# A change to a kernel

A Trainium2 kernel in Tile for eight cores. Each change is traced through the code before it is run; then its result is given, and at the end why.

## The inputs

From the reference program:

~~~python
D_MODEL = 1024
BATCH = 1
SEQ = 512
DEPTH = 2
D_MIX = D_MODEL
SB_HEAD_DIM = 64
SB_HEADS = (D_MIX // 2) // SB_HEAD_DIM
SB_WIDTH = SB_HEADS * SB_HEAD_DIM
SB_BLOCK = 128
GLA_HEADS = 4
GLA_DV = (D_MIX // 2) // GLA_HEADS
GLA_DK = GLA_DV // 2
GLA_K_WIDTH = GLA_HEADS * GLA_DK
GLA_V_WIDTH = GLA_HEADS * GLA_DV
GLA_RANK = 16
GLA_GATE_NORM = 16.0
GLA_CHUNK = 64
D_IN_PROJ = 3 * SB_WIDTH + 2 * GLA_K_WIDTH + 2 * GLA_V_WIDTH + GLA_RANK
N_GROUPS = 4
EXPERTS_PER_GROUP = 8
TOP_K_IN_GROUP = 2
D_EXPERT = 256
N_MOD = 6
EPS = 1e-6
kernel_name = "hybrid_sb_gla_hmoe_adaln"
_drawn_inputs = setup_float32
def setup_float32(seed: int = 0) -> dict:
    key = jax.random.key(0)
    ks = jax.random.split(key, 20)
    f32 = jnp.float32
    nrm = lambda k, shape, s: jax.random.normal(k, shape, f32) * s
    L, D = DEPTH, D_MODEL
    return {
        "x": nrm(ks[0], (BATCH, SEQ, D), 1.0),
        "c": nrm(ks[1], (BATCH, D), 1.0),
        "w_ada": nrm(ks[2], (L, D, N_MOD * D), 0.5 * D ** -0.5),
        "b_ada": nrm(ks[3], (L, N_MOD * D), 0.02),
        "norm_mix": 1.0 + nrm(ks[4], (L, D), 0.02),
        "norm_ffn": 1.0 + nrm(ks[5], (L, D), 0.02),
        "w_in": nrm(ks[6], (L, D, D_IN_PROJ), D ** -0.5),
        "w_gk2": nrm(ks[7], (L, GLA_RANK, GLA_K_WIDTH), GLA_RANK ** -0.5),
        "b_gk": 2.0 + nrm(ks[8], (L, GLA_K_WIDTH), 0.1),
        "q_gain": 1.0 + nrm(ks[9], (L, SB_HEAD_DIM), 0.02),
        "k_gain": 1.0 + nrm(ks[10], (L, SB_HEAD_DIM), 0.02),
        "gla_gain": 1.0 + nrm(ks[11], (L, GLA_DV), 0.02),
        "w_out": nrm(ks[12], (L, D_MIX, D), D_MIX ** -0.5),
        "w_router_grp": nrm(ks[13], (L, D, N_GROUPS), D ** -0.5),
        "b_router_grp": nrm(ks[14], (L, N_GROUPS), 0.01),
        "w_router_exp": nrm(ks[15], (L, D, N_GROUPS * EXPERTS_PER_GROUP), D ** -0.5),
        "b_router_exp": nrm(ks[16], (L, N_GROUPS * EXPERTS_PER_GROUP), 0.01),
        "w_gate": nrm(ks[17], (L, N_GROUPS, EXPERTS_PER_GROUP, D, D_EXPERT), D ** -0.5),
        "w_up": nrm(ks[18], (L, N_GROUPS, EXPERTS_PER_GROUP, D, D_EXPERT), D ** -0.5),
        "w_down": nrm(ks[19], (L, N_GROUPS, EXPERTS_PER_GROUP, D_EXPERT, D), D_EXPERT ** -0.5),
    }
def setup_float32(seed=0):
    import zlib
    import numpy as np
    out = dict(_drawn_inputs(seed))
    spreads = {}
    factors = {'norm_mix': 4.057,
     'norm_ffn': 3.149,
     'b_gk': 3.142,
     'q_gain': 8.0,
     'k_gain': 7.466,
     'gla_gain': 7.547,
     'b_router_grp': 5.635,
     'b_router_exp': 4.292}
    for name, (base, spread) in spreads.items():
        noise = np.random.default_rng([zlib.crc32(name.encode()), seed]).standard_normal(out[name].shape)
        drawn = base * np.exp(spread * noise) if base else spread * noise
        out[name] = __import__('jax').numpy.asarray(drawn.astype(out[name].dtype))
    for name, factor in factors.items():
        out[name] = (out[name] * factor).astype(out[name].dtype)
    return out
def setup_inputs():
    return {k: jnp.asarray(v).astype(jnp.bfloat16) for k, v in setup_float32(0).items()}
~~~

## The kernel

This version passes the check below. Parts that the changes do not touch are left out, as marked.

~~~python
import numpy as np
from concourse import mybir, bass
from concourse.kernels.custom_comms.mesh import (
    tile_mesh_allgather_device,
    tile_mesh_alltoall_device,
)
F32 = mybir.dt.float32
F16 = mybir.dt.float16
BF = mybir.dt.bfloat16
I32 = mybir.dt.int32
ACT = mybir.ActivationFunctionType
OP = mybir.AluOpType
AX = mybir.AxisListType
GROUPS = [list(range(8))]
# ... lines 15 to 27 left out
def _tables():
    i = np.arange(128)
    a, b = i[:, None], i[None, :]
    same = (a // 64) == (b // 64)
    parts = {
        "ident": (a == b) * 1.0,
# ... lines 34 to 51 left out
def kernel(tc, ins, outs):
    nc = tc.nc
    ve, te, gp, sy = nc.vector, nc.tensor, nc.gpsimd, nc.sync
# ... lines 55 to 58 left out
    ) as pp, tc.manual_schedule(
        engines={mybir.EngineType.PE, mybir.EngineType.Activation, mybir.EngineType.DVE}
    ):
        def ps(dt=F32):
            n = 512 if dt == F32 else 1024
            return pp.tile([128, n], dt, name="ps", tag="ps")
        def after(later, earlier, sync=True):
            cls = mybir.DependencyClass.Sync if sync else mybir.DependencyClass.NoSync
            tc.add_manual_dep(
                later.ins, earlier.ins.name, mybir.DependencyInfo(cls, mybir.DependencyReason.DATA), reason="gate"
            )
        sc = nc.scalar
        act_set = sc.preload_act_table_set
        def warm(n, dep=None):
            p = ps()
            for i in range(n):
# ... lines 75 to 90 stand in the diff
        pv = ve.partition_id()
        act_set("natural_log_exp_and_others")
        wz = pool.tile([128, 512], F16, name="wz")
        ve.memset(wz[:], 0.0)
        cb = pool.tile([128, 1], BF, name="cb")
        sy.dma_start(out=cb[:], in_=ins["c"][0].rearrange("(p o) -> p o", o=1))
        wa = [pool.tile([128, 6144], BF, name=f"wa{l}", tag=f"tW{l}") for l in range(2)]
        sy.dma_start(out=wa[0][:, 0:2048], in_=ins["w_ada"][0][:, 0:2048])
        tab = pool.tile([128, tab_np.shape[1]], F16, name="tab")
        sy.dma_start(out=tab[:, 0:128], in_=table[:, 0:128])
        T = {k: tab[:, o : o + n] for k, (o, n) in off.items()}
        xb = pool.tile([128, 4, 1024], BF, name="xb", tag="tC")
        xr = ins["x"][0].rearrange("(t p) d -> p t d", p=128)
        for t in range(4):
            sy.dma_start(out=xb[:, t], in_=xr[:, t])
        vecs = pool.tile([128, 128], BF, name="vecs")
# ... lines 107 to 118 left out
        gqk = [pool.tile([128, 2, 64], BF, name=f"gqk{l}") for l in range(2)]
        small = [pool.tile([128, 68], BF, name=f"small{l}") for l in range(2)]
        wrf = [pool.tile([128, 8, 36], BF, name=f"wrf{l}") for l in range(2)]
        brr = [pool.tile([1, 36], BF, name=f"brr{l}") for l in range(2)]
        def load_win(l):
            wi[l] = pool.tile([128, 8, 528], BF, name=f"wi{l}", tag="wi")
# ... lines 125 to 138 left out
            for k0 in (0, 4):
                for o, s, n in cols:
                    kk = slice(k0, k0 + 4)
# ... lines 142 to 163 left out
        def load_wout(l):
            wo[l] = pool.tile([128, 8, 128], BF, name=f"wo{l}", tag="wo")
# ... lines 166 to 170 left out
        def load_exp(l, gate=None):
            wgu[l] = pool.tile([128, 4, 8, 512], BF, name=f"wgu{l}", tag="wgu")
            wd[l] = pool.tile([128, 4, 2, 1024], BF, name=f"wd{l}", tag="wd")
# ... lines 174 to 188 left out
        gp.tensor_copy(idf[:], T["ident"])
        idb = pool.tile([128, 128], BF, name="idb")
        gp.tensor_copy(idb[:], T["ident"])
        tricf = pool.tile([128, 258], F32, name="tricf")
        gp.tensor_copy(tricf[:, 0:128], T["tric"])
        gp.tensor_copy(tricf[:, 128:256], T["suffc"])
        gp.tensor_copy(tricf[:, 256:258], T["chunk"])
# ... lines 196 to 199 left out
        def rsqrt(out, in_, n, tmp):
            ve.tensor_scalar(tmp, in_, 1.0 / n, EPS, op0=OP.mult, op1=OP.add)
# ... lines 202 to 206 left out
        ve.tensor_scalar(csg[:, 0:1], csg[:, 0:1], 1.0, None, op0=OP.add)
# ... lines 208 to 214 left out
        def gemv(name, jobs, dsts):
            n = len(jobs)
            p = ps()
            for i, (l, j) in enumerate(jobs):
# ... lines 219 to 223 left out
            def send():
                ve.tensor_reduce(
                    mp[:], p[:, 0 : 2 * n].rearrange("p (n t) -> p n t", t=2), axis=AX.X, op=OP.add
                )
                tile_mesh_allgather_device(tc, mg[:], mp[:], "R p f -> S p R f", replica_groups=GROUPS)
            def finish():
                ms = pool.tile([128, n], F32, name=f"ms{name}")
                got = ve.tensor_reduce(ms[:], mg[:].rearrange("p r f -> p f r"), axis=AX.X, op=OP.add)
                o = 0
                for l, j0, j1 in dsts:
                    w = j1 - j0
                    ve.tensor_tensor(mods[:, l, j0:j1], ms[:, o : o + w], vT2[:, l, j0:j1], op=OP.add)
                    o += w
                return got
            return send, finish
        sendA, finA = gemv("A", [(0, j) for j in range(16)], [(0, 0, 16)])
        sendA()
        pvv = ps(BF)
        te.transpose(pvv[:, 0:128], vecs[:], idb[:])
        ve.tensor_copy(vT[:], pvv[:, 0:128])
        xTb = pool.tile([128, 8, 512], BF, name="xTb", tag="wd")
# ... lines 245 to 248 left out
        for t in range(4):
            p = ps(BF)
            for k in range(8):
                te.transpose(p[:, k * 128 : (k + 1) * 128], xb[:, t, k * 128 : (k + 1) * 128], idb[:])
            pxs.append(p)
        for ts in ((0, 1), (2, 3)):
            for t in ts:
                if t < 2:
                    sqj = wk.tile([128, 1024], BF, name="sqj", tag="f2k", bufs=2)
                    sc.activation(sqj[:], xb[:, t], ACT.Square, accum_out=ss0[:, t : t + 1])
            for t in ts:
                (ve.tensor_copy if t % 2 == 0 else sc.copy)(
# ... lines 261 to 266 left out
        def fullgain(dst, l, sc_chunk, nrm):
            ve.scalar_tensor_tensor(
# ... lines 269 to 272 left out
                op0=OP.add,
# ... lines 274 to 276 left out
        after(sy.dma_start(out=wa[0][:, 2048:6144], in_=ins["w_ada"][0][:, 2048:6144]), gotA)
# ... lines 278 to 295 left out
        def shift_copy(sr):
            s16 = wk.tile([2, 2, 528], F16, name="sr")
            cp = ve.tensor_copy if not srn else sc.copy
# ... lines 299 to 302 left out
            sr0s.append(s16)
            srn.append(1)
        def shift_bcast():
            s16 = sr0s.pop()
            pb_, pc = ps(), ps()
            for i in range(2):
                te.matmul(pb_[:], ones16[0:2, :], s16[:, i, 0:512], start=i == 0, stop=i == 1)
            for i in range(2):
                te.matmul(pc[:, 0:16], ones16[0:2, :], s16[:, i, 512:528], start=i == 0, stop=i == 1)
            sc.copy(shw[:, 0:512], pb_[:])
            sc.copy(shw[:, 512:528], pc[:, 0:16])
# ... lines 314 to 319 left out
        for l in range(2):
            g_ = pool.tile([128, 64], F32, name=f"ggb{l}")
            ggb.append(g_)
# ... lines 323 to 332 left out
        def evac1(t, pb, plr, rs):
            ve.scalar_tensor_tensor(
                p1[:, t, 0:512], pb[t][:], rs[:, t : t + 1], shw[:, 0:512], op0=OP.mult, op1=OP.add
# ... lines 336 to 338 left out
            for h in range(2):
                sc.activation(
                    sqk[:],
                    p1[:, t, h * 64 : h * 64 + 64],
                    ACT.Square,
# ... lines 344 to 348 left out
        def evac_lr(plr, rs):
            for t in range(4):
                ve.scalar_tensor_tensor(
                    lrf[:, t],
                    plr[:, t * 16 : t * 16 + 16],
                    rs[:, t : t + 1],
                    shw[:, 512:528],
                    op0=OP.mult,
                    op1=OP.add,
# ... lines 358 to 361 left out
        hhi = pool.tile([128, 8, 512], F16, name="hhi", tag="tA")
# ... lines 363 to 368 left out
        xT = pool.tile([128, 512], F32, name="xT")
        ve.tensor_copy(xT[:].unsqueeze(1), xTb[:, bass.ds(pv, 1), :])
        for t in (2, 3):
            sqj = wk.tile([128, 1024], BF, name="sqj", tag="f2k", bufs=2)
            sc.activation(sqj[:], xb[:, t], ACT.Square, accum_out=ss0[:, t : t + 1])
# ... lines 374 to 376 left out
        def proj0(k, t):
            for i, h in enumerate((hhi, hlo)):
# ... lines 379 to 393 left out
        shift_bcast()
# ... lines 395 to 402 left out
        own = pool.tile([128, 2, 6], F32, name="own")
        ownG = pool.tile([128, 2, 2], F32, name="ownG")
        cst = pool.tile([128, 2, 36], F32, name="cst")
        wrof = pool.tile([128, 2, 36], BF, name="wrof")
        idb1 = pool.tile([128, 1], BF, name="idb1")
        gp.memset(idb1[:], 1.0)
        sf2 = pool.tile([128, 2, 8, 2], F16, name="sf2")
        def router_const(l):
# ... lines 411 to 421 left out
            sc.copy(cst[:, l], p[:, 0:36])
        def mods_send():
            send, finB[0] = gemv(
# ... lines 425 to 428 left out
            return send
        def mods_finish():
            finB[0]()
            fullgain(Gm, 1, 1, 48)
            for l in range(2):
                fullgain(Gf, l, 4, 56)
            for l in range(2):
                ve.tensor_copy(
                    own[:, l, :].unsqueeze(2),
                    mods[:, l].rearrange("p (c d) -> p c d", c=6)[:, :, bass.ds(pv, 1)],
                )
                ve.tensor_copy(ownG[:, l, 0:1], Gm[:, l, bass.ds(pv, 1)])
                ve.tensor_copy(ownG[:, l, 1:2], Gf[:, l, bass.ds(pv, 1)])
            for l in range(2):
                ve.tensor_copy(wrof[:, l], wrf[l][:, bass.ds(pv, 1), :].rearrange("p a b -> p (a b)"))
                ve.tensor_copy(sf2[:, l, :, 0], mods[:, l, 24:32])
                ve.tensor_tensor(sf2[:, l, :, 1], mods[:, l, 24:32], sf2[:, l, :, 0], op=OP.subtract)
            load_win(1)
            load_small(1)
        def overflow(l, h, cnt, posm, cmb, rs, rT, ysend):
            with tc.If(cnt > CAP, preferred_fallthrough_block=False):
                iot = wk.tile([128, CAP], F16, name="iot")
                ve.tensor_copy(iot[:], T["iota"])
                with tc.For_i(1, 512 // CAP, 1):
                    ve.tensor_scalar(iot[:], iot[:], float(CAP), None, op0=OP.add)
                    with tc.For_i(0, 4, 1) as e:
                        oh = wk.tile([128, 4, CAP], F16, name="ohx", tag="az", bufs=3)
                        ve.tensor_tensor(
                            oh[:],
                            iot[:].unsqueeze(1).to_broadcast([128, 4, CAP]),
                            posm[:]
                            .rearrange("p (t e) -> p t e", t=4)[:, :, bass.ds(e, 1)]
                            .to_broadcast([128, 4, CAP]),
                            op=OP.is_equal,
                        )
                        pw = wk.tile([128, 4, CAP], F16, name="pwx", tag="az", bufs=3)
                        ve.tensor_tensor(
                            pw[:], oh[:], cmb[:, :, bass.ds(e, 1)].to_broadcast([128, 4, CAP]), op=OP.mult
                        )
                        ve.tensor_tensor(
                            oh[:], oh[:], rs[:].unsqueeze(2).to_broadcast([128, 4, CAP]), op=OP.mult
                        )
                        xs = wk.tile([64, 1024], F16, name="xs", tag="qdT")
                        for n in range(2):
                            p = ps()
                            for t in range(4):
                                te.matmul(
                                    p[0:64, :],
                                    oh[:, t],
                                    rT[:, 4 * n : 4 * n + 4, t * 128 : (t + 1) * 128],
                                    start=t == 0,
                                    stop=t == 3,
                                )
                            sc.copy(xs[:, n * 512 : (n + 1) * 512], p[0:64, :])
                        p = ps(F16)
                        for k in range(8):
                            te.transpose(
                                p[:, k * 64 : (k + 1) * 64], xs[:, k * 128 : (k + 1) * 128], T["ident"][0:64, 0:64]
                            )
                        xg = wk.tile([128, 8, CAP], F16, name="xgx", tag="az", bufs=3)
                        ve.tensor_tensor(
                            xg[:],
                            p[:, 0:512].rearrange("p (k s) -> p k s", k=8),
                            mods[:, l, 24:32].unsqueeze(2).to_broadcast([128, 8, CAP]),
                            op=OP.add,
                        )
                        p = ps()
                        for k in range(8):
                            te.matmul(
                                p[0:64, :],
                                xg[:, k],
                                wgu[l][:, bass.ds(e, 1), k].rearrange("p a n -> p (a n)"),
                                start=k == 0,
                                stop=k == 7,
                            )
                        si = wk.tile([64, 256], F32, name="six", tag="si", bufs=2)
                        sc.activation(si[:], p[0:64, 0:256], ACT.Silu)
                        act = wk.tile([64, 256], F16, name="actx", tag="act", bufs=2)
                        ve.tensor_tensor(act[:], si[:], p[0:64, 256:512], op=OP.mult)
                        p = ps(F16)
                        for f in range(2):
                            te.transpose(
                                p[:, f * 64 : (f + 1) * 64], act[:, f * 128 : (f + 1) * 128], T["ident"][0:64, 0:64]
                            )
                        aT = wk.tile([128, 2, 64], F16, name="aTx", tag="aT", bufs=2)
                        ve.tensor_copy(aT[:].rearrange("p f s -> p (f s)"), p[:, 0:128])
                        yc = wk.tile([64, 1024], F16, name="ycx", tag="kiT")
                        for n in range(2):
                            p = ps()
                            for f in range(2):
                                te.matmul(
                                    p[0:64, :],
                                    aT[:, f],
                                    wd[l][:, bass.ds(e, 1), f, n * 512 : (n + 1) * 512].rearrange(
                                        "p a n -> p (a n)"
                                    ),
                                    start=f == 0,
                                    stop=f == 1,
                                )
                            sc.copy(yc[:, n * 512 : (n + 1) * 512], p[0:64, :])
                        p = ps(F16)
                        for t in range(4):
                            te.transpose(p[0:64, t * 128 : (t + 1) * 128], pw[:, t], T["ident"])
                        pst = wk.tile([64, 512], F16, name="pstx", tag="at16")
                        sc.copy(pst[:], p[0:64, 0:512])
                        for k in range(8):
                            p = ps()
                            te.matmul(
                                p[:, 0:256],
                                yc[:, k * 128 : (k + 1) * 128],
                                pst[:, h * 256 : h * 256 + 256],
                                start=True,
                                stop=True,
                            )
                            ve.tensor_tensor(ysend[:, h, k], ysend[:, h, k], p[:, 0:256], op=OP.add)
        for l in range(2):
            DT = F32 if l == 0 else F16
            idn = idf[:] if l == 0 else T["ident"]
            if l == 1:
                ly[0] = 1
                rs1 = pool.tile([128, 4], F32, name="rs1")
                ss = pool.tile([128, 4], F32, name="ss1")
                got = ve.tensor_reduce(ss[:], ssg[:].rearrange("p r f -> p f r"), axis=AX.X, op=OP.add)
                rsqrt(rs1[:], ss[:], 1024.0, ss[:])
                gains(1, got)
                load_exp(1, got)
# ... lines 555 to 557 left out
                for t in range(4):
                    for k in range(8):
                        lh = rA[:, t // 2, k, (t % 2) * 128 : (t % 2) * 128 + 128]
# ... lines 561 to 573 left out
            if l == 0:
                ngains = []
                for i in range(2):
                    ng_ = pool.tile([128, 1], F32, name=f"ngain{i}")
                    ngains.append(ng_)
# ... lines 579 to 591 left out
            for t in range(4):
                te.transpose(pl[0:64, t * 128 : (t + 1) * 128], lr2[:, t], T["ident"])
            lrT = wk.tile([64, 512], F16, name="lrT")
            sc.copy(lrT[:], pl[0:64, 0:512])
# ... lines 596 to 599 left out
            if l == 0:
# ... lines 601 to 603 left out
                sc.copy(K2[:, :, 0:64], kn)
                ve.tensor_tensor(qn, p1[:, :, 0:64], rkv[:, :, 0:1].to_broadcast([128, 4, 64]), op=OP.mult)
                sc.copy(Q2[:, :, 0:64], qn)
# ... lines 607 to 634 left out
            if l == 0:
                for t in range(4):
                    te.transpose(pk[:, t * 128 : (t + 1) * 128], K2[:, t], T["ident"])
                for t in range(4):
                    te.transpose(pq[:, t * 128 : (t + 1) * 128], Q2[:, t, 0:128], T["ident"])
                for t in range(4):
                    te.transpose(pq[0:64, 512 + t * 128 : 512 + (t + 1) * 128], Q2[:, t, 128:192], T["ident"])
# ... lines 642 to 645 left out
                sc.copy(qT[0:64, 512:1024], pq[0:64, 512:1024])
            else:
                for t in range(4):
                    te.transpose(pk[0:64, t * 128 : (t + 1) * 128], qkn[:, t, 64:128], T["ident"])
                for t in range(4):
                    te.transpose(pq[0:64, t * 128 : (t + 1) * 128], qkn[:, t, 0:64], T["ident"])
# ... lines 652 to 656 left out
            tA_, tB_, tC_ = (
                (tricf[:, 0:128], tricf[:, 128:256], tricf[:, 256:258])
                if l == 0
                else (T["tric"], T["suffc"], T["chunk"])
# ... lines 661 to 663 left out
            def score(i):
                n, parts = banks[i]
                z = ps()
                for kb, o in parts:
                    zr = z[:, o : o + 512 - kb * 128]
                    kc = slice(kb * 128, (kb + 1) * 128)
# ... lines 670 to 674 left out
                zs.append(z)
            azs = []
            def clamp(i):
# ... lines 678 to 680 left out
                azs.append(az)
# ... lines 682 to 687 left out
            def spmax_a(i):
                n = banks[i][0]
                sp = pool.tile([128, 512], F16, name=f"sp{i}_{l}", tag=f"sp{i}")
                ve.scalar_tensor_tensor(sp[:, 0:n], zs[i][:, 0:n], 1.0, azs[i][:, 0:n], op0=OP.mult, op1=OP.max)
                spt[i] = sp
            def spmax_b(i):
# ... lines 694 to 696 left out
                ve.tensor_tensor(
                    dg, dg, T["mdiag"].unsqueeze(1).to_broadcast([128, len(parts), 128]), op=OP.mult
# ... lines 699 to 702 left out
            def suffix(i, mid=None):
                n, parts = banks[i]
                s = ps()
                for kb, o in parts:
                    te.matmul(s[:, o : o + 512 - kb * 128], T["negtri"], sps[kb], start=True, stop=kb == 3)
                    for k2 in range(kb + 1, 4):
                        te.matmul(
                            s[:, o + (k2 - kb) * 128 : o + 512 - kb * 128],
                            T["negone"],
                            sps[k2],
                            start=False,
                            stop=k2 == 3,
                        )
                w = pool.tile([128, 512], F16, name=f"w{i}_{l}", tag=f"w{i}")
# ... lines 717 to 720 left out
                ve.tensor_tensor(
                    dg, dg, T["mincl"].unsqueeze(1).to_broadcast([128, len(parts), 128]), op=OP.mult
# ... lines 723 to 745 left out
            kw = wk.tile([128, 256], DT, name=f"kw{l}", tag="kw")
# ... lines 747 to 751 left out
            gp.tensor_tensor(v3(kw[:]), p1[:, :, 320:384], v3(e13[:, 256:512]), op=OP.mult)
# ... lines 753 to 773 left out
            sc.copy(qdT[:], pqd[0:64, :])
# ... lines 775 to 782 left out
            for n in range(7):
                t, o = n // 2, (n % 2) * 64
                te.matmul(
                    pkv[n % 2][0:64, t * 128 : (t + 1) * 128],
                    kw[o : o + 64, t * 64 : (t + 1) * 64],
# ... lines 788 to 808 left out
            for t in range(4):
                ops_ = [(T["diff"], v(t)) for v in vts]
                if t:
                    ops_ += [(T["carry"], v(t - 1)) for v in vts]
                for n, (a_, b_) in enumerate(ops_):
# ... lines 814 to 820 left out
            for n in range(1, 8):
                m = n - 1
                kvp = pkv[m % 2][0:64, (m // 2) * 128 : (m // 2 + 1) * 128]
                st = pool.tile([64, 128], DT, name=f"st{n}_{l}", tag=f"st{n}")
                if n == 1:
                    ve.tensor_copy(st[:], kvp)
                else:
                    ve.scalar_tensor_tensor(
                        st[:], sts[m][:], dec[:, m : m + 1], kvp, op0=OP.mult, op1=OP.add
                    )
                sts.append(st)
# ... lines 832 to 839 left out
                if n == 2:
                    ve.tensor_tensor(
                        scT[:],
                        psc[:].rearrange("p (t n) -> p t n", t=4),
                        T["mgla"].unsqueeze(1).to_broadcast([128, 4, 128]),
# ... lines 845 to 847 left out
            sc.copy(du[:, 0].rearrange("p t d -> p (t d)"), pdu[:, 0:256])
# ... lines 849 to 857 left out
                )
            suffix(1)
            for n in range(1, 8):
                t, cch = n // 2, n % 2
                te.matmul(
                    pobs[t // 2][cch * 64 : cch * 64 + 64, (t % 2) * 128 : (t % 2 + 1) * 128],
                    qdm[:, n * 64 : (n + 1) * 64],
                    sts[n][:],
                    start=False,
                    stop=n in (2, 3, 6, 7),
                )
            if l == 0:
                mp()
                ve.tensor_tensor(
                    du[:, 1].rearrange("p t d -> p (t d)"),
                    pdu[:, 0:256],
# ... lines 874 to 879 stand in the diff
            for t in range(4):
                sc.activation(
                    ob2[:],
                    pobs[t // 2][:, (t % 2) * 128 : (t % 2 + 1) * 128],
                    ACT.Square,
                    accum_out=so[:, t : t + 1],
                )
            rsqrt(ro[:], so[:], 128.0, so[:])
            def obps(t):
                ve.scalar_tensor_tensor(
                    ob_[:, t, 64:128],
                    pobs[t // 2][:, (t % 2) * 128 : (t % 2) * 128 + 64],
                    ro[:, t : t + 1],
                    U[:, 1, t * 64 : t * 64 + 64],
                    op0=OP.mult,
# ... lines 895 to 900 left out
            for t in range(4):
                for n, v in enumerate(vts):
                    te.matmul(
                        po[0:64, t * 128 : (t + 1) * 128],
                        v(t),
                        T["ident"],
# ... lines 907 to 928 left out
            sc.copy(chi[0:64, :], po[0:64, :])
            if l == 0:
                sc.activation(chi[64:128, :], pot[64:128, 0:512], ACT.Copy, scale=ngain[64:128, :])
            else:
                ve.tensor_scalar(chi[64:128, :], pot[64:128, 0:512], ngain[64:128, :], None, op0=OP.mult)
            srcs = [chi]
            if l == 0:
                clo = pool.tile([128, 512], F16, name="clo")
                ve.tensor_tensor(clo[0:64, :], po[0:64, :], chi[0:64, :], op=OP.subtract)
                ve.scalar_tensor_tensor(
                    clo[64:128, :],
                    pot[64:128, :],
                    ngain[64:128, :],
                    chi[64:128, :],
                    op0=OP.mult,
# ... lines 944 to 960 stand in the diff
            alo = wk.tile([128, 512], F16, name="alo")
            x2 = wk.tile([128, 512], BF, name="x2b")
            a16 = wk.tile([128, 512], F16, name="a16")
            sts_ = wk.tile([128, 2, 74], F32, name="sts_")
            at16 = wk.tile([128, 512], F16, name="at16")
            pat = ps(F16)
            pys = [ps(), ps()]
            def outproj(h, i):
                for k in range(8):
                    te.matmul(
                        pys[h][:, 0:256],
                        wo[l][:, k],
                        rc[i][:, h, k],
                        start=i == 0 and k == 0,
                        stop=i == len(rc) - 1 and k == 7,
                    )
            def update(h):
                hs = slice(h * 256, h * 256 + 256)
                ve.scalar_tensor_tensor(
                    xT[:, hs], pys[h][:, 0:256], own[:, l, 2:3], xT[:, hs], op0=OP.mult, op1=OP.add
                )
                ve.tensor_scalar(a16[:, hs], xT[:, hs], ownG[:, l, 1:2], None, op0=OP.mult)
                sc.activation(x2[:, hs], xT[:, hs], ACT.Square)
                ve.scalar_tensor_tensor(
                    alo[:, hs], xT[:, hs], ownG[:, l, 1:2], a16[:, hs], op0=OP.mult, op1=OP.subtract
                )
            def stat(h):
                pst = ps()
                for j in range(2):
                    sl = slice((2 * h + j) * 128, (2 * h + j + 1) * 128)
                    te.matmul(pst[:, j * 37 + 36 : j * 37 + 37], x2[:, sl], idb1[:], start=True, stop=True)
# ... lines 992 to 997 stand in the diff
            outproj(1, 0)
            stat(0)
            if len(rc) > 1:
                outproj(1, 1)
            update(1)
            for t in (0, 1):
                te.transpose(pat[:, t * 128 : (t + 1) * 128], a16[:, t * 128 : (t + 1) * 128], T["ident"])
            stat(1)
# ... lines 1006 to 1014 stand in the diff
            lgt = wk.tile([128, 4, 37], F32, name="lgt")
            for h in range(2):
                red = ve.tensor_reduce(
                    lgt[:, 2 * h : 2 * h + 2].rearrange("p t f -> p (t f)"),
                    stg[:, h].rearrange("p r f -> p f r"),
                    axis=AX.X,
                    op=OP.add,
                )
            rs = wk.tile([128, 4], F32, name="rs")
            rst = wk.tile([128, 4], F32, name="rst")
            rsqrt(rs[:], lgt[:, :, 36], 1024.0, rst[:])
            warm(7, red)
            lo = wk.tile([128, 4, 36], F32, name="lo")
            ve.tensor_tensor(
                lo[:], lgt[:, :, 0:36], rs[:].unsqueeze(2).to_broadcast([128, 4, 36]), op=OP.mult
            )
            ve.tensor_tensor(lo[:], lo[:], cst[:, l].unsqueeze(1).to_broadcast([128, 4, 36]), op=OP.add)
# ... lines 1032 to 1037 left out
            ve.scalar_tensor_tensor(
# ... lines 1039 to 1043 left out
                op1=OP.add,
# ... lines 1045 to 1055 left out
            te.matmul(
                ppos[:, 0:16], T["pretri"], mk16[:].rearrange("p t e -> p (t e)"), start=True, stop=False
# ... lines 1058 to 1067 left out
            posm = wk.tile([128, 16], F16, name="posm")
            ve.scalar_tensor_tensor(
                posm[:],
# ... lines 1071 to 1074 left out
                op1=OP.add,
# ... lines 1076 to 1078 left out
            def oh_scale(t):
                ve.tensor_scalar(ohs[t], ohs[t], rs[:, t : t + 1], None, op0=OP.mult)
            for t in range(4):
                ve.tensor_tensor(
                    ohs[t],
                    T["iota"].unsqueeze(1).to_broadcast([128, 4, CAP]),
                    posm[:, 4 * t : 4 * t + 4].unsqueeze(2).to_broadcast([128, 4, CAP]),
# ... lines 1086 to 1091 left out
            cmb = wk.tile([128, 4, 4], F32, name="cmb")
            ve.tensor_tensor(
                cmb[:], emo[:], m8[:, :, 0].unsqueeze(2).to_broadcast([128, 4, 4]), op=OP.subtract
# ... lines 1095 to 1102 left out
            sc.activation(cmb[:], cmb[:], ACT.Exp)
            gs = wk.tile([128, 4], F32, name="gs")
            ve.tensor_reduce(gs[:], ge[:], axis=AX.X, op=OP.add)
            ve.tensor_scalar(dm[:], dm[:], 1.0, None, op0=OP.add)
# ... lines 1107 to 1109 left out
            ve.tensor_tensor(cmb[:], cmb[:], cw[:].unsqueeze(2).to_broadcast([128, 4, 4]), op=OP.mult)
            ve.reciprocal(rst[:], rs[:])
            cmr = wk.tile([128, 4, 4], F32, name="cmr")
            ve.tensor_tensor(cmr[:], cmb[:], rst[:].unsqueeze(2).to_broadcast([128, 4, 4]), op=OP.mult)
# ... lines 1114 to 1116 left out
            pgs = [ps() for _ in range(4)]
            for t in range(4):
                for k in range(8):
                    te.matmul(
                        pgs[k // 2][:, (k % 2) * 256 : (k % 2) * 256 + 256],
                        rT[:, k, t * 128 : (t + 1) * 128],
# ... lines 1123 to 1126 left out
            for k in range(8):
                p = pgs[k // 2][:, (k % 2) * 256 : (k % 2) * 256 + 256]
                if k in (0, 1, 4, 5):
                    ve.tensor_scalar(xg[:, k], p, mods[:, l, 24 + k : 25 + k], None, op0=OP.add)
# ... lines 1131 to 1146 left out
            act_set("silu_and_others")
            ycs = []
            acts16 = []
            def gate_up(pr, k0, k1, p):
                for k in range(k0, k1):
                    for h in range(2):
                        e = 2 * pr + h
# ... lines 1154 to 1166 left out
            def act_t(act):
                pt = ps(F16)
                for f in range(2):
                    te.transpose(pt[:, f * 128 : (f + 1) * 128], act[:, f * 128 : (f + 1) * 128], T["ident"])
# ... lines 1171 to 1173 left out
            def down(pr, aT):
                yc = wk.tile([128, 1024], F16, name="yc", bufs=2)
                for n in range(2):
                    p = ps()
                    for f in range(2):
                        for h in range(2):
                            te.matmul(
                                p[h * 64 : h * 64 + 64, :],
                                aT[:, f, h * 64 : (h + 1) * 64],
                                wd[l][:, 2 * pr + h, f, n * 512 : (n + 1) * 512],
# ... lines 1184 to 1186 left out
                    (sc.copy if n == 0 else ve.tensor_copy)(yc[:, n * 512 : (n + 1) * 512], p[:])
                ycs.append(yc)
            pga, pgb = ps(), ps()
            gate_up(0, 0, 8, pga)
            cnt = nc.values_load(
# ... lines 1192 to 1197 left out
            PS = []
            for p2 in range(2):
                p = ps(F16)
                for t in range(4):
                    te.transpose(
                        p[:, t * 128 : (t + 1) * 128],
                        PW[:, 4 * t + 2 * p2 : 4 * t + 2 * p2 + 2].rearrange("p e s -> p (e s)"),
                        T["ident"],
                    )
                s_ = pool.tile([128, 512], F16, name=f"PS{p2}")
                sc.copy(s_[:], p[:, 0:512])
                PS.append(s_)
            aT0 = act_t(act0)
            gate_up(1, 4, 8, pgb)
            act1 = swiglu(pgb)
            down(0, aT0)
            aT1 = act_t(act1)
# ... lines 1215 to 1314 stand in the diff
                        out=outs[0][0, h * 256 : h * 256 + 256].rearrange("(t p) d -> p t d", p=128),
                        in_=ro_[:, 2 * h : 2 * h + 2].rearrange("p t r d -> p t (r d)"),
                    )
                    if h == 0:
                        after(st_, last)
~~~

## The check

Each version is built for the chip and then run in the instruction-level simulator with its race detector on. The run must end, and the outputs must be finite and agree with the reference within bounds. A version can fail by a data race, a semaphore race, a deadlock, NaN or inf, wrong values, a read of memory that it has not written, or a refusal by the build. The simulator fills memory that was never written with NaN and refuses most reads of bytes that still belong to an earlier tile. Tile gives a tile its slot at its first write; tiles of one tag take their slots in the order in which the code first writes them, while other ready work may be reordered; a deadlock over slots is found when the kernel is built. The race detector takes semaphore waits and drains, with what follows from them, as order. Queue order serves between TensorE's matmuls and transposes, except in the row-tile case below; on another engine it does not order a compute instruction's write after an earlier compute instruction's read, whatever the distance. It also counts as data races, when nothing orders them, two engines on one PSUM bank and 32-partition quadrant, reads included; two matmuls from different row tiles of one tiling mode into one bank and quadrant; and two Pool instructions in which different Q7 cores both read or both write the same 16 partitions, the cores being counted from each operand's start partition. A wait on an engine's compute instruction covers its earlier compute instructions. Most reads of SBUF or PSUM bytes last written under another tensor's name are refused, padding included.

## Change 1, to the kernel above

~~~diff
--- before.py
+++ after.py
@@ -75,16 +75,18 @@
                 m = te.matmul(p[:], wz[:, 0:128], wz[:], start=True, stop=True)
                 if i == 0 and dep is not None:
                     after(m, dep)
-        def exchange(pairs):
-            with tc.collective(
-                replica_groups=GROUPS, shared_outs=[o for o, _, _ in pairs], sems=len(pairs)
-            ) as cc:
-                inc = [
-                    cc.remote_dma_broadcast_einops(o, i, remote_sem=cc.sems[n], **kw)
-                    for n, (o, i, kw) in enumerate(pairs)
-                ]
-                for n, (o, i, kw) in enumerate(pairs):
-                    cc.wait_inc(cc.sems[n], inc[n], acquire=[o])
+        class Exchange:
+            def __init__(self, outs_):
+                self.cm = tc.collective(replica_groups=GROUPS, shared_outs=outs_, sems=len(outs_))
+                self.cc = self.cm.__enter__()
+                self.n = 0
+            def send(self, o, i, kw):
+                cc, n = self.cc, self.n
+                self.n += 1
+                inc = cc.remote_dma_broadcast_einops(o, i, remote_sem=cc.sems[n], **kw)
+                cc.wait_inc(cc.sems[n], inc, acquire=[o])
+            def close(self):
+                self.cm.__exit__(None, None, None)
         AG = dict(repeat="R p f -> S p R f")
         A2A = dict(rearrange="R p S f -> S p R f")
         pid = sy.partition_id()
@@ -874,6 +876,13 @@
                     du[:, 0].rearrange("p t d -> p (t d)"),
                     op=OP.subtract,
                 )
+            stg = pool.tile([128, 2, 8, 74], F32, name="stg", tag="tW1")
+            rT = pool.tile([128, 8, 512], F16, name="rT", tag="tC")
+            rc = [
+                pool.tile([128, 2, 8, 256], F16, name=f"rc{i}", tag="t" + "AB"[i])
+                for i in range(2 if l == 0 else 1)
+            ]
+            xc = Exchange([r_[:, h] for h in range(2) for r_ in rc] + [stg[:, h] for h in range(2)] + [rT[:]])
             ob2 = wk.tile([128, 128], F32, name="ob2")
             so = wk.tile([128, 4], F32, name="so")
             ro = wk.tile([128, 4], F32, name="ro")
@@ -944,17 +953,9 @@
                     op1=OP.subtract,
                 )
                 srcs.append(clo)
-            rc = [
-                pool.tile([128, 2, 8, 256], F16, name=f"rc{i}", tag="t" + "AB"[i])
-                for i in range(len(srcs))
-            ]
-            exchange(
-                [
-                    (rc[i][:, h], srcs[i][:, h * 256 : h * 256 + 256], AG)
-                    for h in range(2)
-                    for i in range(len(srcs))
-                ]
-            )
+            for h in range(2):
+                for i in range(len(srcs)):
+                    xc.send(rc[i][:, h], srcs[i][:, h * 256 : h * 256 + 256], AG)
             if l == 0:
                 mods_finish()
             warm(16 if l == 0 else 10)
@@ -992,6 +993,7 @@
                     te.matmul(pst[:, j * 37 : j * 37 + 36], a16[:, sl], wrof[:, l], start=True, stop=False)
                     te.matmul(pst[:, j * 37 : j * 37 + 36], alo[:, sl], wrof[:, l], start=False, stop=True)
                 ve.tensor_copy(sts_[:, h], pst[:, 0:74])
+                xc.send(stg[:, h], sts_[:, h], AG)
             for i in range(len(rc)):
                 outproj(0, i)
             update(0)
@@ -1006,9 +1008,8 @@
             for t in (2, 3):
                 te.transpose(pat[:, t * 128 : (t + 1) * 128], a16[:, t * 128 : (t + 1) * 128], T["ident"])
             sc.copy(at16[:], pat[:, 0:512])
-            stg = pool.tile([128, 2, 8, 74], F32, name="stg", tag="tA")
-            rT = pool.tile([128, 8, 512], F16, name="rT", tag="tC")
-            exchange([(stg[:, h], sts_[:, h], AG) for h in range(2)] + [(rT[:], at16[:], AG)])
+            xc.send(rT[:], at16[:], AG)
+            xc.close()
             router_const(l)
             if l == 0:
                 srp = shift_rows(1)
@@ -1215,100 +1216,88 @@
             down(1, aT1)
             yrecv = pool.tile([128, 2, 8, 256], F16, name="yrecv", tag="tW1")
             ysend = pool.tile([128, 2, 8, 256], F16, name="ysend", tag="tW0")
-            with tc.collective(replica_groups=GROUPS, shared_outs=[yrecv[:, h] for h in range(2)], sems=2) as cc:
-                inc = []
-                for h in range(2):
-                    for k2 in range(4):
-                        p = ps()
-                        for k in (2 * k2, 2 * k2 + 1):
-                            for pr in range(2):
-                                te.matmul(
-                                    p[:, (k % 2) * 256 : (k % 2) * 256 + 256],
-                                    ycs[pr][:, k * 128 : (k + 1) * 128],
-                                    PS[pr][:, h * 256 : h * 256 + 256],
-                                    start=pr == 0,
-                                    stop=pr == 1,
-                                )
-                        (sc.copy if k2 % 2 else ve.tensor_copy)(
-                            ysend[:, h, 2 * k2 : 2 * k2 + 2].rearrange("p k n -> p (k n)"), p[:]
-                        )
-                    overflow(l, h, cnt, posm, cmb, rs, rT, ysend)
-                    if h == 1:
-                        cc.wait_inc(cc.sems[0], inc[0], acquire=[yrecv[:, 0]])
-                    inc.append(
-                        cc.remote_dma_broadcast_einops(yrecv[:, h], ysend[:, h], remote_sem=cc.sems[h], **A2A)
-                    )
-                    if h == 1:
-                        cc.wait_inc(cc.sems[1], inc[1], acquire=[yrecv[:, 1]])
-            if l == 0:
-                act_set("natural_log_exp_and_others")
+            if l == 0:
                 rA = pool.tile([128, 2, 8, 256], F16, name="rA", tag="tB")
                 a16m = pool.tile([128, 512], F16, name="a16m")
                 ssg = pool.tile([128, 8, 4], F32, name="ssg")
                 ssp = pool.tile([128, 4], F32, name="ssp")
                 x2 = wk.tile([128, 512], BF, name="x2b")
-                pss = ps()
                 outs_ = [rA[:, 0], rA[:, 1], ssg[:]]
             else:
                 xo16 = pool.tile([128, 512], BF, name="xo16", tag="a16m")
-                pf = [ps(BF), ps(BF)]
                 xf = pool.tile([128, 4, 128], BF, name="xf")
-                ro_ = pool.tile([128, 4, 8, 128], BF, name="ro_", tag="tC")
+                ro_ = pool.tile([128, 4, 8, 128], BF, name="ro_", tag="tA")
                 outs_ = [ro_[:, 2 * h : 2 * h + 2] for h in range(2)]
-            with tc.collective(replica_groups=GROUPS, shared_outs=outs_, sems=len(outs_)) as cc:
-                inc = []
-                for h in range(2):
-                    hs = slice(h * 256, h * 256 + 256)
-                    p = ps()
-                    for k in range(8):
-                        te.matmul(p[:, 0:256], T["ident"], yrecv[:, h, k], start=k == 0, stop=k == 7)
-                    ve.scalar_tensor_tensor(
-                        (xT if l == 0 else xo16)[:, hs],
-                        p[:, 0:256],
-                        own[:, l, 5:6],
-                        xT[:, hs],
-                        op0=OP.mult,
-                        op1=OP.add,
+            xc = Exchange([yrecv[:, h] for h in range(2)] + outs_)
+            def scatter(h, k2):
+                p = ps()
+                for k in (2 * k2, 2 * k2 + 1):
+                    for pr in range(2):
+                        te.matmul(
+                            p[:, (k % 2) * 256 : (k % 2) * 256 + 256],
+                            ycs[pr][:, k * 128 : (k + 1) * 128],
+                            PS[pr][:, h * 256 : h * 256 + 256],
+                            start=pr == 0,
+                            stop=pr == 1,
+                        )
+                return p
+            def scatter_copy(h, k2, p):
+                (sc.copy if k2 % 2 else ve.tensor_copy)(
+                    ysend[:, h, 2 * k2 : 2 * k2 + 2].rearrange("p k n -> p (k n)"), p[:]
+                )
+            def ysum(h):
+                p = ps()
+                for k in range(8):
+                    te.matmul(p[:, 0:256], T["ident"], yrecv[:, h, k], start=k == 0, stop=k == 7)
+                return p
+            for k2 in range(4):
+                scatter_copy(0, k2, scatter(0, k2))
+            early = [scatter(1, 0), scatter(1, 1)]
+            overflow(l, 0, cnt, posm, cmb, rs, rT, ysend)
+            xc.send(yrecv[:, 0], ysend[:, 0], A2A)
+            for k2 in range(4):
+                scatter_copy(1, k2, early[k2] if k2 < 2 else scatter(1, k2))
+            overflow(l, 1, cnt, posm, cmb, rs, rT, ysend)
+            xc.send(yrecv[:, 1], ysend[:, 1], A2A)
+            if l == 0:
+                act_set("natural_log_exp_and_others")
+            for h in range(2):
+                hs = slice(h * 256, h * 256 + 256)
+                p = ysum(h)
+                ve.scalar_tensor_tensor(
+                    (xT if l == 0 else xo16)[:, hs],
+                    p[:, 0:256],
+                    own[:, l, 5:6],
+                    xT[:, hs],
+                    op0=OP.mult,
+                    op1=OP.add,
+                )
+                if l == 0:
+                    if h == 0:
+                        shift_bcast()
+                    ve.tensor_scalar(a16m[:, hs], xT[:, hs], ownG[:, 1, 0:1], None, op0=OP.mult)
+                    sc.activation(x2[:, hs], xT[:, hs], ACT.Square)
+                    xc.send(rA[:, h], a16m[:, hs], AG)
+                else:
+                    pf = ps(BF)
+                    for j in range(2):
+                        t = 2 * h + j
+                        te.transpose(pf[:, j * 128 : j * 128 + 128], xo16[:, t * 128 : (t + 1) * 128], idb[:])
+                    last = sc.copy(xf[:, 2 * h : 2 * h + 2].rearrange("p t d -> p (t d)"), pf[:, 0:256])
+                    xc.send(
+                        ro_[:, 2 * h : 2 * h + 2],
+                        xf[:, 2 * h : 2 * h + 2],
+                        dict(repeat="R p t d -> S p t R d"),
                     )
-                    if l == 0:
-                        if h == 0:
-                            shift_bcast()
-                        ve.tensor_scalar(a16m[:, hs], xT[:, hs], ownG[:, 1, 0:1], None, op0=OP.mult)
-                        sc.activation(x2[:, hs], xT[:, hs], ACT.Square)
-                        inc.append(
-                            cc.remote_dma_broadcast_einops(rA[:, h], a16m[:, hs], remote_sem=cc.sems[h], **AG)
-                        )
-                    else:
-                        for t in (2 * h, 2 * h + 1):
-                            te.transpose(
-                                pf[h][:, (t % 2) * 128 : (t % 2) * 128 + 128],
-                                xo16[:, t * 128 : (t + 1) * 128],
-                                idb[:],
-                            )
-                        last = sc.copy(
-                            xf[:, 2 * h : 2 * h + 2].rearrange("p t d -> p (t d)"), pf[h][:, 0:256]
-                        )
-                        inc.append(
-                            cc.remote_dma_broadcast_einops(
-                                ro_[:, 2 * h : 2 * h + 2],
-                                xf[:, 2 * h : 2 * h + 2],
-                                remote_sem=cc.sems[h],
-                                repeat="R p t d -> S p t R d",
-                            )
-                        )
-                if l == 0:
-                    for t in range(4):
-                        te.matmul(
-                            pss[:, t : t + 1],
-                            x2[:, t * 128 : (t + 1) * 128],
-                            idb1[:],
-                            start=True,
-                            stop=True,
-                        )
-                    ve.tensor_copy(ssp[:], pss[:, 0:4])
-                    inc.append(cc.remote_dma_broadcast_einops(ssg[:], ssp[:], remote_sem=cc.sems[2], **AG))
-                for n, o in enumerate(outs_):
-                    cc.wait_inc(cc.sems[n], inc[n], acquire=[o])
+            if l == 0:
+                pss = ps()
+                for t in range(4):
+                    te.matmul(
+                        pss[:, t : t + 1], x2[:, t * 128 : (t + 1) * 128], idb1[:], start=True, stop=True
+                    )
+                ve.tensor_copy(ssp[:], pss[:, 0:4])
+                xc.send(ssg[:], ssp[:], AG)
+            xc.close()
             if l == 1:
                 for h in range(2):
                     st_ = sy.dma_start(
~~~

### Trace

1. Hunks in order.
 - Hunk 1: `exchange(pairs)` becomes class `Exchange`. It opens `tc.collective` by `__enter__`, numbers sends with `self.n`, and puts a `wait_inc` right behind each send.
 - Hunk 2: `stg` (now tag tW1), `rT` (tC) and `rc` (tA, tB) are created before the `ob2` work, and one collective opens over them.
 - Hunk 3: the `rc` exchange becomes sends.
 - Hunk 4: `stat(h)` sends `stg[:, h]`.
 - Hunk 5: `rT` is sent and the collective closed.
 - Hunk 6: the yrecv collective and the closing one merge. `ro_` moves from tC to tA, `early` holds two PSUM tiles over `overflow(l, 0, ...)`, and `pf` and `pss` are made later.

2. Semaphore numbering, first collective. The outs are `[r_[:, h] for h in range(2) for r_ in rc]`, then `stg[:, h]`, then `rT[:]`.
 - Layer 0: rc0h0, rc1h0, rc0h1, rc1h1, stg0, stg1, rT make 7, so `sems=7`.
 - Sends: the loop `for h` / `for i` uses n = 0 to 3 in that order. `stat(0)` uses 4, `stat(1)` uses 5, `at16` uses 6.
 - Layer 1: `rc` has one entry, and so has `srcs` (`clo` is appended only when `l == 0`). This gives n = 0 to 4 of 5.
 - Each semaphore has one increment source per peer and one wait. The count closes.

3. Second collective. Layer 0 outs are yrecv0, yrecv1, rA0, rA1, ssg; sends 0 and 1 follow the two overflows, 2 and 3 come in the `h` loop, 4 is ssg. Layer 1 outs are yrecv0, yrecv1, ro_0, ro_1; sends are 0 to 3. `a16m` [128, 256] with `AG` into `rA[:, h]` is unchanged, as is `xf` with its own repeat string. No mismatch.

4. Can waiting at once hang the cores? In layer 0, `send` issues rc0h0 to all peers, then waits on sem 0, before rc1h0. Every core runs one program, so each has issued send n before it reaches wait n. If the scheduler moves Pool work, it does so alike on all cores, and wait n still names its own `inc`. The first unsatisfied wait thus always has its send already issued on every peer. Waiting sooner costs time only. A send after a wait in one open collective also stood in the old text: `if h == 1: cc.wait_inc(cc.sems[0], ...)` preceded the second remote DMA.

5. Does the early opening take a slot that is still being read? Layer 0:
 - tA and tB: `hhi`, and `hlo` as the other half of the `(hhi, hlo)` pair, are read in `proj0`, far above. The `hlo` allocation line is left out.
 - tC: `xb` is read by the transposes and Squares near the start.
 - tW1: `wa[1]` is read by gemv. The second gemv is made in `mods_send`, whose call is left out. The printed `mp()` in the block directly above the opening fits the returned `send`, but its binding is not printed. Were that gemv later, nothing printed would make its matmuls need `stg`, so a late slot would delay the ready signal and no more.

6. Layer 1 for the same tags.
 - tA: layer-0 `rc[0]` was last read by `outproj` in layer 0.
 - tB: `rA` is not touched, since `rc` has only index 0.
 - tC: layer-0 `rT` was last read in the gather and in layer 0's overflow.
 - tW1: layer-0 `yrecv` was last read by `ysum`.
 All these readers precede the opening in code order, and the collective's readiness follows their release.

7. Does `ro_` or `rA` overlap something still read inside the merged collective? `overflow` reads `rT[:, 4 * n : 4 * n + 4, ...]` after the opening. With `ro_` still in tC, its opening would have to wait for those reads. It is in tA, whose holder `rc[0]` of layer 1 was read last in `outproj(1, 0)`. `rA` takes tB after `xg`, read last in `gate_up(1, 4, 8, pgb)`. `yrecv` takes tW1 after `stg`, read last by the `lgt` reductions. All are finished before the opening.

8. Sizes: `stg` is 2·8·74·4 = 4736 bytes against 6144·2 = 12288 for `wa[1]`. `ro_` is 4·8·128·2 = 8192 bytes, equal to `hhi`. No tag grows.

9. Source buffers. `sts_[:, 0]` is read by its DMA while `stat(1)` writes `sts_[:, 1]`; the bytes are disjoint. `ysend[:, 0]` is in flight while copies and `overflow(l, 1, ...)` write `ysend[:, 1, ...]`; also disjoint. `overflow(l, 0, ...)` changes `ysend[:, 0]` before `xc.send(yrecv[:, 0], ysend[:, 0], A2A)`, a tracked dependency. `stg` is read only after both stat sends with their waits; `rT` is read after its wait.

10. PSUM in the merged block. Four `scatter(0, k2)` tiles are copied out in turn. `early` then holds two banks with PE data until after overflow 0. Does the overflow, creating 16 `ps` tiles per pass (2, 1, 1, 1, 2, 1, 8), need those two? Its widest stretch keeps one or two tiles alive, and slots come from a free pool, not by fixed rotation. The bank total of `pp` is left out, but `pgs` holds four at once. Two held plus two needed fits four. A strict rotation over the tag would have met a held tile; the free pool removes that.

11. Are `early` values still right after the dynamic loop? The matmuls `scatter(1, 0)` and `scatter(1, 1)` read `ycs` and `PS`. The overflow writes tags az, qdT, si, act, aT, kiT and at16, plus `iot` and `ysend`, none of them `PS` or `ycs`. Each scatter bank has two column groups, one after the other: k even, pr 0 `start`, pr 1 stop, then k odd with its own `start`. The Trainium skill's PSUM page says `first_mm` clears bits and not data; the first half is finished by then, so its sums stay. The copies come after on DVE and ScalarE as tracked readers, in another bank from any overflow tile.

12. The wait on yrecv0 now stands before the second `tc.If`. Peers send yrecv0 after their own first If, which needs nothing from the collective. Differing branches delay a peer but do not block it.

13. Work now inside the first collective: `mods_finish`, `warm`, `outproj`, `update`. `mods_finish` reads `mg`, reduces on DVE and starts local loads. It issues no collective, and neither does anything else printed between `Exchange(...)` and `xc.close()`. `router_const` and `shift_rows(1)` stay behind the close.

14. Layer tail. `ysum(0)` reads `yrecv[:, 0]` after acquire; PE has issued every scatter before it, so no send waits behind it. `pf` is one BF bank per h, two transposes of 128 columns at even offsets, each element landing in place. `pss` is written after both Squares, and `ssp` is copied before its send. `x2` rebinds after the last `stat`, so that closure reads the right tile. `last` is set at h = 1 before `after(st_, last)`.

15. Weighing. Semaphore indices, tags, slots and sources close. The riskiest new access is the pair of `early` banks held across the dynamic overflow, closed by the copies at `early[k2] if k2 < 2` together with free-pool slots. The next is `stg` in tW1 while `wa[1]` may be recent; tile release orders it. What remains uncertain is unseen builder behaviour with a longer-lived collective. The forecast is a pass.

Verdict before the run: it passes the check (chance of passing: 77 in 100).

### Result

The version deadlocked.

~~~text
concourse.bass_interp.DeadlockException: Deadlock detected!
Tile ps_1421 (needed by I-1387, BassTileConditionalBlock from kernel.py::451) is waiting for a slot of tag 'ps' (without tag= or offset=, a tile's tag is its name) of pool 'ps' (bufs=8); only 2 of that tag's slots are held (by ps_1377, ps_1382), but this control-flow block can't start until as many are free as its body uses.
If the tiles on a line above must be live at the same time, raise bufs= for their tag or give some of them another tag.
Core 0, ins I-1502, InstRemoteDMABroadcastHostgenTriggerAnt from kernel.py::86 deadlocked waiting for instruction I-1483, InstTensorTensor from kernel.py::545 to complete in instruction I-1502
Core 0, ins I-1502, InstRemoteDMABroadcastHostgenTriggerAnt from kernel.py::86 deadlocked waiting for instruction I-1480, InstTensorTensor from kernel.py::545 to complete in instruction I-1502
Core 0, ins I-1503, InstRemoteWaitInc from kernel.py::87 deadlocked waiting for instruction I-1502, InstRe
~~~

## Trying a fix

The first line says that `ps_1421`, needed by the conditional block I-1387 at kernel.py::451, waits for a slot of tag `ps`: two of 8 are held, by `ps_1377` and `ps_1382`. These fit the two tiles in `early`, whose copies stand behind `overflow(l, 0, ...)`. The block cannot start until its body's slots are free. One pass creates 2+1+1+1+2+1+8 = 16 `ps` tiles, so its use can reach all 8 slots; the message shows six are too few. The copies wait behind the block, and the block for their slots. The I-1502 line is a consequence: the send waits for the `ysend` adds at 545. Its last line is cut. A repair can empty both banks before the If. Copying there keeps the early matmuls; `ysend[:, 1]` is untouched by overflow 0. The second overflow has no such tile.

~~~diff
--- before.py
+++ after.py
@@ -1253,9 +1253,10 @@
             for k2 in range(4):
                 scatter_copy(0, k2, scatter(0, k2))
-            early = [scatter(1, 0), scatter(1, 1)]
+            for k2 in range(2):
+                scatter_copy(1, k2, scatter(1, k2))
             overflow(l, 0, cnt, posm, cmb, rs, rT, ysend)
             xc.send(yrecv[:, 0], ysend[:, 0], A2A)
-            for k2 in range(4):
-                scatter_copy(1, k2, early[k2] if k2 < 2 else scatter(1, k2))
+            for k2 in range(2, 4):
+                scatter_copy(1, k2, scatter(1, k2))
             overflow(l, 1, cnt, posm, cmb, rs, rT, ysend)
             xc.send(yrecv[:, 1], ysend[:, 1], A2A)
~~~

No scatter tile now lives across either conditional block, so all 8 `ps` slots can be freed. The early copies write `ysend[:, 1, 0:4]`, while overflow 0 and send 0 use only `ysend[:, 0]`; overflow 1 still follows all four copies of its half. No tile or semaphore is added. The remaining risk is a second fault in the long collective, such as an ordering or slot fault in the tail that this deadlock hid. Chance of passing: 83 in 100.

The patched version passed the check.

The run confirms that emptying the two scatter banks before `overflow(l, 0, ...)` removes the deadlock, and no second fault showed; it was not run on a chip. The patch cures the fault. The matmuls of `scatter(1, 0)` and `scatter(1, 1)` stay ahead of the block, but their copies move there too and now precede the first send in code order. The merged collectives and the immediate sends are kept.

## Why change 1 failed

The rule comes from the message: an `If` starts only when as many slots of a tag are free as its body uses for the tiles first written in it, since it is scheduled as one unit. `tc.manual_schedule` lists Activation and DVE, so copies written after it stay after it. Before the change, each half's four copies stood ahead of its `overflow`, and no later scatter had been issued, so no scatter bank was held there.

On a chip. The build stops while the instructions are being ordered, so no program exists and nothing reaches a chip.

The trace in hindsight. Step 10 found the place and closed it wrongly: "Its widest stretch keeps one or two tiles alive, and slots come from a free pool, not by fixed rotation". It assumed that the conditional starts on the slots of its widest stretch, as straight code does, and did not test that the `If` is entered as a unit. The limit was also derivable: a `ps` tile of 512 F32 fills a 2 KiB bank, and the Trainium skill's PSUM page gives 8 banks per partition. The step's own count of 16 exceeds the six that `early` leaves. Step 15 repeated "free-pool slots" as a closing reason.

Steps 4 and 12 are false where they treat `cc.wait_inc` as something that stalls ("Waiting sooner costs time only", "The wait on yrecv0 now stands before the second `tc.If`"). By default it only declares the coming count and holds no engine; this core's later accesses to the `acquire=` buffers wait.

To carry over. When a change keeps tiles of a tag live across a `tc.If`, count the tiles of that tag that the body creates, up to `bufs`, as the most that it can use, add those held, and compare with `bufs`; then check whether the reads that release the held tiles stand after the block on a manually ordered engine or depend on the block.
